# A change to a kernel

A Trainium2 kernel in raw Bass. Each change is traced through the code before it is run; then its result is given, and at the end why.

## The inputs

From the reference program:

~~~python
D_MODEL = 2048
BATCH = 1
SEQ = 256
DEPTH = 1
DILATED_GROUPS = ((128, 1), (512, 4), (2048, 16))
N_ATTN_GROUPS = len(DILATED_GROUPS)
HEADS_PER_GROUP = 4
HEAD_DIM = 128
N_ATTN_HEADS = N_ATTN_GROUPS * HEADS_PER_GROUP
QKV_W = N_ATTN_HEADS * HEAD_DIM
ATTN_OUT = HEADS_PER_GROUP * HEAD_DIM
REL_BUCKETS = 32
REL_MAX_DIST = 2048
D_INNER = 2 * D_MODEL
SSM_HEAD_DIM = 64
SSM_HEADS = D_INNER // SSM_HEAD_DIM
SSM_GROUPS = 8
HEADS_PER_SSM_GROUP = SSM_HEADS // SSM_GROUPS
D_STATE = 128
CONV_K = 4
CHUNK = 128
CONV_DIM = D_INNER + 2 * SSM_GROUPS * D_STATE
D_FF = ((8 * D_MODEL // 3 + 255) // 256) * 256
SPLITS = (QKV_W, QKV_W, QKV_W, D_INNER, CONV_DIM, SSM_HEADS, D_MODEL, D_MODEL)
N_IN = sum(SPLITS)
EPS = 1e-6
BRANCH_WIDTH = D_MODEL // 2
N_BRANCH = 3
PLE_DIM = 256
NORM_EPS = 1e-6
LRU_BLOCK = 64
LRU_BLOCKS = BRANCH_WIDTH // LRU_BLOCK
CONV_WIDTH = 4
LRU_C = 8.0
NSA_HEADS = BRANCH_WIDTH // HEAD_DIM
NSA_KV_HEADS = 2
CMP_BLOCK = 32
CMP_STRIDE = 16
def setup_inputs(seed=0):
    out = dict(first_inputs(seed))
    for name, value in second_inputs(seed + 1).items():
        if name != "x":
            out[name + "_2"] = value
    return out
def setup_inputs(seed=0):
    import zlib
    import numpy as np
    out = dict(_drawn_inputs(seed))
    spreads = {}
    factors = {'b_mod': 3.621,
     'conv_b': 8.0,
     'd_skip': 4.404,
     'ssm_norm_w': 3.161,
     'conv_b_2': 2.744,
     'lru_ba_2': 52.161,
     'lru_bx_2': 22.084,
     'cmp_pos_2': 8.0,
     'nsa_q_gain_2': 8.0,
     'nsa_k_gain_2': 8.0,
     'fox_q_gain_2': 8.0,
     'fox_k_gain_2': 8.0}
    for name, (base, spread) in spreads.items():
        noise = np.random.default_rng([zlib.crc32(name.encode()), seed]).standard_normal(out[name].shape)
        drawn = base * np.exp(spread * noise) if base else spread * noise
        out[name] = jnp.asarray(drawn.astype(out[name].dtype))
    for name, factor in factors.items():
        out[name] = (out[name] * factor).astype(out[name].dtype)
    return out
~~~

## The kernel

This version passes the check below. Parts that the changes do not touch are left out, as marked.

~~~python
from contextlib import ExitStack
import numpy as np
import concourse.bass as bass
from concourse import mybir
F32 = mybir.dt.float32
F32R = mybir.dt.float32r
ALU = mybir.AluOpType
ACT = mybir.ActivationFunctionType
AX = mybir.AxisListType
P = 128
S = 256
D = 2048
# ... lines 13 to 19 left out
PHASES = [
    ("ple", 2, 8), ("qs", 12, 12), ("qkv", 24, 24), ("dt", 1, 1), ("gs", 16, 16),
    ("ssm0", 40, 40), ("sp0", 16, 16), ("ssm1", 40, 40), ("sp1", 16, 16),
    ("ap", 4, 8), ("ga", 16, 16), ("wo", 16, 16),
    ("fi", 88, 88), ("fo", 64, 16),
    ("lx", 8, 8), ("bf", 1, 0), ("lg", 8, 8), ("nq", 28, 20), ("bra", 24, 32),
    ("ng", 8, 8), ("fx", 24, 24), ("brb", 24, 32), ("fg", 8, 8), ("brc", 24, 32),
    ("w2", 16, 16), ("pg", 16, 16),
]
C0, E0 = {}, {}
_c = _e = 0
for _n, _k, _r in PHASES:
    C0[_n], E0[_n] = _c, _e
    _c, _e = _c + _k, _e + _r
CHUNKS = _c
KFO = 11
NFO = 64
NQT = [8, 9, 10, 11] + list(range(8)) + list(range(12, 20))
ZAFTER = (8, 9, 11, 12, 14, 15, 17, 18)
NQ = []
for _n, _t in enumerate(NQT):
    NQ.append(("tile", _n))
    NQ += [("hidden", _j) for _j, _a in enumerate(ZAFTER) if _a == _n + 1]
WHOLE = [C0["bf"]] + [C0["nq"] + _p for _p, (_kind, _) in enumerate(NQ) if _kind == "hidden"]
def halved(c):
    return c + 1 - sum(w <= c for w in WHOLE)
CST = [
    ("c", 16), ("bmod", 96), ("n1", 16), ("n2", 16), ("fin", 16), ("cw", 48 * 4), ("cb", 48),
    ("dtb", 1), ("alog", 1), ("dsk", 32), ("ssmn", 32), ("rel", 12),
    ("b2", 125), ("cw2", 32), ("cb2", 8), ("ba", 8), ("bx", 8), ("lam", 8), ("pos", 64),
# ... lines 50 to 64 left out
def first_and_second_block(nc, w16, w11, wm, cst_d, onehot, xt, pt, wab, cw2, out):
    ctx = ExitStack()
    with ctx:
# ... lines 68 to 72 left out
        def sem(name):
            return ctx.enter_context(nc.semaphore(name))
# ... lines 75 to 96 left out
        def C(name, a=0, n=1):
            return cst[:, CO[name] + a:CO[name] + a + n]
        def Cd(name, a):
            return cst[:, CO[name] + a:CO[name] + a + 1]
        ident = C("ident", 0, 128)
# ... lines 102 to 119 left out
        qkv = sb("qkv", [P, 36, S], W)
# ... lines 121 to 191 left out
        nk = sb("nk", [P, 20, S], R2)
# ... lines 193 to 205 left out
        fx = sb("fx", [P, 24, S], R2)
# ... lines 207 to 225 left out
        used = sem("used")
        evac = sem("evac")
        summed = sem("summed")
# ... lines 229 to 262 left out
        xdd_ok, s0_mm, s0_ev = sem("xdd_ok"), sem("s0_mm"), sem("s0_ev")
        y_sc, y_h = sem("y_scaled"), sem("y_high")
        y_mm, y_ev, sq_ok = sem("y_mm"), sem("y_ev"), sem("sq_ok")
        sq_sum = sem("squares_added")
        ssq_mm, ssq_v, ssq_r, grp = sem("ssq_mm"), sem("ssq_v"), sem("ssq_r"), sem("grp_done")
        gs_st, gs_in = sem("gs_st"), [sem("gs_in0"), sem("gs_in1")]
        x1_st, x2_in = sem("x1_st"), sem("x2_in")
        x1_q = [sem(f"x1_quarter{n}") for n in range(4)]
        x1_in = [sem(f"x1_in{n}") for n in range(4)]
        accs_free, u_hi, u_lo, lead_q = sem("accs_free"), sem("unnormed_high"), sem("unnormed_low"), sem("lead_quarter")
        mg_ok, hid_ok, m2_ok, x1_ok, gs_used, x1f_st = (sem(n) for n in ("mg_ok", "hid_ok", "m2_ok", "x1_ok", "gs_used", "x1f_st"))
        pad_ok = sem("pad_ok")
        out_ok, out_st = sem("out_ok"), sem("out_st")
        uc_ok, wab_in, lru_mm, lru_g, lru_s, lru_e, lru_w, lru_q, lru_y = (sem("lru_" + n) for n in (
            "conv", "weights", "mm", "gates", "silu", "exps", "squares", "roots", "y"))
        lam_x = sem("lam")
        yb_ok = sem("yb_ok")
# ... lines 280 to 285 stand in the diff
        hct_mm, hct_ev = sem("hidden_turned"), sem("hidden_moved")
        hid_ev = sem("hidden_parts_taken")
        tm_free = sem("tm_free")
        p_ok, p_land, h_ok = sem("p_ok"), sem("p_land"), sem("h_ok")
        e_sq, e_st, e_in = sem("squares"), sem("e_stored"), sem("e_loaded")
        SH0, _p = {}, 0
        for name, n in (("fi", 44), ("pg", 16)):
            SH0[name] = _p
            _p += n
        NMOD1 = 8
        YB = (3, 4, 0, 1)
        XT = (1, 5, 3, 4)
        B2, _b = {}, 0
        for name, n in (("lx", 8), ("lg", 8), ("mga", 16), ("bf", 1), ("nq", 20), ("ng", 8), ("mgb", 16),
                        ("fx", 24), ("fg", 8), ("mgc", 16)):
            B2[name] = _b
            _b += n
        NSA_N = [4, 6, 8, 10, 12, 16]
        BATCH = [(kind, 4 * g, q) for g in range(2) for q in (1, 0) for kind in range(3)]
        BATCH += [(3, 4 * g, q) for g in range(2) for q in (1, 0)]
        NSA_B = 12
        RIDES = {b: [2 * b + 2, 2 * b + 3] for b in range(11)} | {11: []}
        RIDES |= {NSA_B + b: [4 * b + n for n in range(4)] for b in range(4)}
# ... lines 309 to 315 stand in the diff
            for i in range(r):
                lead, t = name in LEADS and i < 4, i - 4 if name in LEADS and 4 <= i < 7 else None
                triple = t is not None
                conv = name[:3] == "ssm" and i % 10 < 6
                by_dve = lead or conv or name in SUMS or name[:2] == "br" and i % 4 >= 2
                _n[by_dve] += 1
                e = len(FREED)
                if lead or name in ("sp0", "sp1") and i == 2:
                    REGION.append((2 + i, 0))
                elif triple:
                    REGION.append(((e + 1) % 2 if t == 0 else E0[name] % 2, 1 if t == 2 else 0))
                else:
                    REGION.append((e % 2, 0))
                SHARED.append(1 if t == 1 else 0)
                WIDE.append(conv or name in SUMS and not triple and not lead)
                FREED.append((by_dve, _n[by_dve]))
        QBANKS = (pw[:, 1, :], pw[:, 2, :], accp[:, 0, :], accp[:, 1, :], pw[:, 3, :], pw[:, 4, :])
        QACC = [b[:, wide(h, S)] for b in QBANKS for h in range(2)]
        def acc_of(e):
            bank, half = REGION[e]
            if bank >= 2:
                return pw[:, bank - 2, :]
            return accp[:, bank, :] if WIDE[e] else accp[:, bank, half * S:half * S + S]
        def out_of(n):
            by_dve, count = FREED[n - 1]
            return (summed if by_dve else evac), count
# ... lines 342 to 345 left out
        for n0, c0, k, per in ((8, C0["qkv"] + 2, 20, 1.1), (13, C0["ssm0"] + 11, 4, 10), (14, C0["sp0"] + 4, 8, 1.4), (16, C0["sp1"] + 4, 8, 1.4), (18, C0["ga"] + 2, 4, 3),
                               (19, C0["wo"] + 2, 4, 2), (20, C0["fi"] + 10, 16, 4)):
            for i in range(k):
                MPIECE.setdefault(c0 + int(i * per), []).append(int(4 * n0) + i)
        MWAIT = {C0["ssm0"] + 3: (dt_ev, 1), C0["sp0"] + 3: (grp, 5), C0["sp1"] + 3: (grp, 9), C0["fi"] + 3: (used, 2 * C0["fi"])}
        MDVE = {c - 2: ms for c, ms in MPIECE.items()}
        MLAST = {m // 4: c for c, ms in MDVE.items() for m in ms if m % 4 == 3}
        MLAST[13] = C0["sp0"] + 2
# ... lines 354 to 372 left out
        def _(sp):
# ... lines 374 to 387 left out
            def load(c):
                if c >= 4:
                    sp.wait_ge(used, 2 * (c - 4) + 2)
                if C0["fo"] <= c < C0["lx"]:
                    n = c - C0["fo"]
                    sp.dma_start(raw[:, c % 4, 0:KFO, :], w11[n:n + 1].rearrange("a p k n -> p (a k) n")).then_inc(raw_in[c % 4], 16)
                else:
                    n = c if c < C0["fo"] else c - NFO
# ... lines 396 to 408 left out
            for c in range(C0["qkv"], CHUNKS):
# ... lines 410 to 423 left out
        def _(pe):
            def chunk(c, e, rhs, nk=16, start=True, stop=True, after=None):
                if start:
                    pe.wait_ge(*out_of(after or e - 1))
                pe.wait_ge(lo_done, halved(c))
                for k in range(nk):
                    x2 = rhs(k)
                    wh, wl = whi[:, c % 4, k, :], wlo[:, c % 4, k, :]
                    first, last = start and k == 0, stop and k == nk - 1
                    mm = product(acc_of(e), wh, wl, x2, first, last, WIDE[e])
                    if k == 7 or k == nk - 1:
                        mm.then_inc(used, 1)
# ... lines 436 to 450 left out
            def tile_of_eighth(n, i):
# ... lines 452 to 462 left out
                if s % 8 == 7:
                    mm.then_inc(used, 1)
            def leads(c, e, ready, hi, lo, n, rms, quarters_of=None):
                for i in range(4):
                    acc = acc_of(e + i)
                    pe.wait_ge(lo_done, halved(c + i))
                    for k in range(16):
# ... lines 470 to 477 left out
                        if k in (7, 15):
                            mm.then_inc(used, 1)
                        elif quarters_of == i and k in (3, 11):
                            mm.then_inc(lead_q, 1)
            def triple(c, e, n, after):
                pe.wait_ge(*out_of(after))
                for q in range(4):
                    pe.wait_ge(quarter_lo, 4 * (n - 1) + q + 1)
                    for i in range(3):
                        if q == 0:
                            pe.wait_ge(lo_done, halved(c + i))
                        for k in range(4 * q, 4 * q + 4):
                            wh, wl = whi[:, (c + i) % 4, k, :], wlo[:, (c + i) % 4, k, :]
                            acc = acc_of(e + i)
# ... lines 492 to 494 left out
                        if q == 3:
                            mm.then_inc(used, 2)
# ... lines 497 to 516 left out
            def halves(c, e, rhs, kts, ms=1, hs=range(2)):
                pe.wait_ge(lo_done, halved(c))
                for h in hs:
                    n = 8 // kts // ms
                    for r in range(n):
                        eh = e + (h * n + r)
                        if eh >= 2:
                            pe.wait_ge(*out_of(eh - 1))
# ... lines 525 to 530 left out
                    mm.then_inc(used, 1)
# ... lines 532 to 534 left out
            for g in range(3):
                mm = pe.matmul(pw[0:4, 1 + g, :], C("rel", 4 * g, 4)[0:33, :], oneh[0:33, g, :], start=True, stop=True)
# ... lines 537 to 549 left out
            for n in range(8):
                for i in range(24):
# ... lines 552 to 558 left out
                    if n == 0 and i == 8:
                        pe.wait_ge(*out_of(8))
# ... lines 561 to 563 left out
            for c in range(C0["qkv"], C0["gs"]):
                e = E0["qkv"] + c - C0["qkv"]
                chunk(c, e, acts, after={E0["qkv"]: E0["qs"] + 6, E0["qkv"] + 1: E0["qs"] + 8}.get(e))
                if c in MSUM:
                    mod_block(MSUM[c])
            pe.wait_ge(*out_of(E0["qs"] + 12))
# ... lines 570 to 573 left out
            for n in range(6):
                if n >= 2:
                    pe.wait_ge(tp_ev, n - 1)
                for m in range(2):
                    for t in range(2):
                        mm = pe.transpose(pw[:, 4 + n % 2, (2 * m + t) * P:(2 * m + t + 1) * P],
                                          qkv[:, 24 + 2 * n + m, t * P:(t + 1) * P], ident)
                mm.then_inc(tp_mm, 1)
            def logits(u):
                j, q = UNITS[u]
                nk = P * (q + 1)
# ... lines 585 to 587 left out
                for g in range(3):
                    mm = pe.matmul(flat[:, g * S:g * S + nk], qkv[:, 4 * g + j, q * P:(q + 1) * P],
                                   qkv[:, 12 + 4 * g + j, 0:nk], start=True, stop=True)
# ... lines 591 to 685 left out
            def opened(h):
                c0, e0 = C0[f"sp{h}"], E0[f"sp{h}"]
                for i in range(3):
                    if i < 2:
                        pe.wait_ge(*out_of(e0 + i - 1))
# ... lines 691 to 693 left out
                    for k in range(12):
                        product(acc_of(e0 + i), whi[:, (c0 + i) % 4, k, :], wlo[:, (c0 + i) % 4, k, :], ys(k), k == 0, False, True)
                pe.wait_ge(grp, 4 * h + 5)
                for i in range(3):
                    for k in range(12, 16):
                        mm = product(acc_of(e0 + i), whi[:, (c0 + i) % 4, k, :], wlo[:, (c0 + i) % 4, k, :], ys(k), False, k == 15, True)
                    mm.then_inc(used, 2)
# ... lines 701 to 721 left out
            for c in range(4):
                pe.wait_ge(lo_done, halved(C0["ap"] + c))
                for h in range(2):
                    e = E0["ap"] + 2 * c + h
                    pe.wait_ge(*out_of(e - 1))
# ... lines 727 to 731 left out
                    mm.then_inc(used, 1)
# ... lines 733 to 735 left out
            eight("wo", merged, late(merged, 15, acts_ok, 2))
            leads(C0["fi"], E0["fi"], 0, lambda k: uh2[k // 8][:, k % 8, :], lambda k: ul2[k // 8][:, k % 8, :], SW,
                  lambda: rms_summed(2, S))
            triple(C0["fi"] + 4, E0["fi"] + 4, 1, E0["fi"])
            for c in range(C0["fi"] + 7, C0["fo"]):
                chunk(c, E0["fi"] + c - C0["fi"], acts, after=E0["fi"] + 5 if c == C0["fi"] + 7 else None)
                if c in MSUM:
                    mod_block(MSUM[c])
            def down(i):
                for m in range(2):
                    for q in range(4):
# ... lines 747 to 749 left out
                        chunk(C0["fo"] + 4 * m + q + 8 * i, E0["fo"] + m + 2 * i, rhs,
                              nk=KFO, start=q == 0, stop=q == 3)
# ... lines 752 to 780 left out
            for k in range(16):
                mm = pe.matmul(pw[32 * (k % 4):32 * (k % 4) + 32, 5, 0:S], raw[:, c % 4, k, 0:32], accM[:, k, :],
                               start=k < 4, stop=k >= 12, skip_group_check=True)
                if k in (7, 15):
                    mm.then_inc(used, 1)
# ... lines 786 to 816 left out
            def hidden_parts(j, c):
# ... lines 818 to 821 left out
                for h in range(2):
# ... lines 823 to 828 left out
                    mm.then_inc(used, 1)
            for p, (kind, n) in enumerate(NQ):
                c = C0["nq"] + p
# ... lines 832 to 834 left out
                chunk(c, E0["nq"] + n, acts)
                if n == 4:
                    pe.wait_ge(zf_ok, 2)
                    for t in range(2):
                        mm = pe.transpose(pw[:, 4, t * P:(t + 1) * P], zf[:, t * P:(t + 1) * P], ident)
                    mm.then_inc(gn_mm, 1)
                if n - 2 in NSA_N:
                    head_sum(NSA_N.index(n - 2))
            pe.wait_ge(hid_ev, 2)
            pe.wait_ge(gn_ok, 1)
            for n in range(4):
                mm = pe.matmul(pw[:, 4, 30 * n:30 * n + 30], hcp[:, n // 2, n % 2 * P:n % 2 * P + P], fold[:, 0:30], start=True, stop=True)
            mm.then_inc(hct_mm, 1)
            branch_chunk("a", 0)
            pe.wait_ge(cw2_in, 16)
            pe.wait_ge(hct_ev, 1)
            for m in range(2):
                pe.matmul(pw[:, 0, 0:30], cw2s[:, 0, m, :], hc[:, 0, m, :], start=m == 0, stop=m == 1)
            for x in range(2):
                for m in range(2):
                    mm = pe.matmul(pw[0:15, 1, x * P:(x + 1) * P], hc[:, 1, m, 15 * x:15 * x + 15], cw2s[:, 1, m, :], start=m == 0, stop=m == 1)
            mm.then_inc(kc_mm, 1)
            transposes([nk[:, n, :] for n in (14, 15, 18, 19)], 6)
            head_sum(6, 30)
            branch_chunk("a", 1)
            def att_logits(b):
                kind, h0, q = BATCH[b]
                n = P * (q + 1) if kind else 15
                if b in (0, NSA_B):
                    pe.wait_ge(hn_ok, 7 if b == 0 else 15)
                    pe.wait_ge(tp_ev, 8 if b == 0 else 12)
                if b:
                    pe.wait_ge(aA, 8 + b)
                for r in range(4):
                    h = h0 + r
                    kv = h0 // 4
                    o = pw[:, r // 2, (r % 2) * S:(r % 2) * S + n]
                    qq = (fx if kind == 3 else nk)[:, h, q * P:(q + 1) * P]
                    kk = (kcT[:, 15 * kv:15 * kv + 15], nk[:, 12 + kv, 0:n], nk[:, 16 + kv, 0:n], fx[:, 8 + h, 0:n])[kind]
                    mm = pe.matmul(o, qq, kk, start=True, stop=kind != 3)
                    if kind == 3:
# ... lines 876 to 934 left out
            for c in range(25):
                if c < 24:
                    chunk(C0["fx"] + c, E0["fx"] + c, acts)
# ... lines 938 to 945 left out
                if c >= 18 and c % 2 == 0:
                    pe.wait_ge(*out_of(E0["fx"] + c))
                    transposes([fx[:, c - 2, :], fx[:, c - 1, :]], c // 2 - 1)
# ... lines 949 to 953 left out
            for n in range(24):
                branch_chunk("c", n)
            merged2 = lambda k: m2_2[:, k]
            pe.wait_ge(m2_ok, 1)
            sixteen("w2", merged2, late(merged2, 15, acts_ok, 8), {8: lambda: rms_summed(4, S, sqF[:, 0, :])})
            pe.wait_ge(h_ok, 1)
            sixteen("pg", acts, late(acts, 15, h_ok, 2))
        @block.scalar
        def _(act):
            def hi(c):
                if c >= CHUNKS or c in WHOLE:
                    return
                act.wait_ge(raw_in[c % 4], c // 4 * 16 + 16)
                if c >= 4:
                    act.wait_ge(used, 2 * (c - 4) + 2)
                k = KFO if C0["fo"] <= c < C0["lx"] else 16
# ... lines 970 to 975 stand in the diff
                act.activation(out, accp[0:rows, bank, half * S:half * S + n], func, **kw).then_inc(evac, 1)
            def root(n, o, v):
                act.wait_ge(rv, n)
                act.activation(o, v, ACT.Sqrt).then_inc(rs, 1)
            LN = {"n": 0}
            def inverse_root(o, v, t, scale=1.0, bias=None):
                kw = {} if bias is None else {"bias": bias}
                LN["n"] += 1
                act.activation(t, v, ACT.Ln, scale=scale, **kw).then_inc(ln_ok, 1)
                return LN["n"], lambda: act.activation(o, t, ACT.Exp, scale=-0.5)
            def log_root(n, o, v, t):
                act.wait_ge(rv, n)
                count, finish = inverse_root(o, v, t)
                act.wait_ge(ln_ok, count)
                finish().then_inc(rs, 1)
            def warm_root():
# ... lines 992 to 994 left out
            act.activation(cact[:, :], C("c", 0, 16), ACT.Silu).then_inc(cact_ok, 1)
            for n in range(2):
                act.activation(nudge[:, n:n + 1], C("c", n, 1), ACT.Copy).then_inc(silu_d, 1)
            act.activation(nudge[:, 2:3], C("c"), ACT.Copy).then_inc(s0_ev, 1)
# ... lines 999 to 1017 left out
            def embed_take(c, h):
                act.wait_ge(used, 2 * (C0["ple"] + c) + h + 1)
# ... lines 1020 to 1039 left out
            act.wait_ge(*out_of(8))
            hi(C0["qkv"])
            for g in range(3):
                act.wait_ge(used, 2 * C0["qkv"] - 2 + g)
                for i in range(4 * g, 4 * g + 4):
                    act.activation(qkv[:, i, :], QACC[i], ACT.Copy).then_inc(evac, 1)
                if g == 0:
                    hi(C0["qkv"] + 1)
            for c in range(C0["qkv"], C0["dt"]):
                split_hi(c + 1)
                j = c - C0["qkv"] - 2
# ... lines 1051 to 1061 left out
            act.activation(aneg[0:64, :], C("alog")[0:64, :], ACT.Exp).then_inc(spe, 1)
            def gs_take(c):
# ... lines 1064 to 1066 left out
                take(C0["gs"] + c, E0["gs"] + c, gsb[:, c % 8, :], ACT.Sigmoid)
                if c % 4 == 3:
                    n = c // 4
                    act.wait_ge(*out_of(E0["gs"] + c + 1))
# ... lines 1071 to 1080 left out
            def bias(u):
                j, q = UNITS[u]
                nk = P * (q + 1)
                src = bass.AP(tensor=bw_d.tensor, offset=bw_d.offset + j * P * 1536 + 255 - P * q,
                              ap=[[1535, P], [512, 3], [1, nk]])
                act.dma_start(biasT[:, u % 2, :, 0:nk], src).then_inc(bias_in[u % 2], 16)
            gs_take(1)
            act.wait_ge(brow_st, 80)
            bias(0)
            bias(1)
# ... lines 1091 to 1094 left out
            for u in range(8):
                j, q = UNITS[u]
                act.wait_ge(aA, u + 1)
                if u + 2 < 8:
                    bias(u + 2)
                act.activation(lgt[:, u % 2, 0:3, 0:P * (q + 1)], lgt[:, u % 2, 0:3, 0:P * (q + 1)], ACT.Exp,
                               bias=nmx[:, u % 2, 0:1], accum_out=sums[:, u % 2, 0:1]).then_inc(aX, 1)
# ... lines 1102 to 1111 left out
            def group(i, h, gg):
# ... lines 1113 to 1117 left out
                for j in range(10):
# ... lines 1119 to 1127 left out
                    if j == 2:
# ... lines 1129 to 1131 left out
                        for r in range(8):
                            for t in range(2):
                                act.activation(dec[:, r, t, :], acb[:, r, t, :], ACT.Relu, scale=-1.0, bias=acn[:, t, one(g * 8 + r)])
# ... lines 1135 to 1147 left out
                    else:
                        if j == 6:
                            act.wait_ge(grp, g + 1)
                        take(c, e, sz[:, j - 6, :], ACT.Silu)
# ... lines 1152 to 1158 left out
            def shape(e, buf, func, **kw):
                act.wait_ge(*out_of(e + 1))
# ... lines 1161 to 1173 left out
            for c in range(4):
                split_hi(C0["ap"] + c + 1)
                for h in range(2):
                    act.wait_ge(used, 2 * (C0["ap"] + c) + h + 1)
# ... lines 1178 to 1180 left out
            act.wait_ge(used, 2 * C0["ga"])
# ... lines 1182 to 1189 left out
            for i in range(4):
# ... lines 1191 to 1193 left out
                for j in range(4 * i, 4 * i + 4):
# ... lines 1195 to 1197 left out
                    take(C0["ga"] + j, E0["ga"] + j, tm[:, j % 4, :], ACT.Sigmoid)
# ... lines 1199 to 1201 left out
            def unnormed(j):
                act.wait_ge(*out_of(E0["wo"] + j + 1))
                act.activation(sqw[:, j % 2, :], x1[:, j, :], ACT.Square)
                act.activation(uh2[j // 8][:, j % 8, 0:S], x1[:, j, :], ACT.Copy, scale=gain2[:, one(j)]).then_inc(u_hi, 1)
            for j in range(16):
                split_hi(C0["wo"] + j + 1)
                if j:
                    unnormed(j - 1)
            hi(C0["fi"] + 2)
# ... lines 1211 to 1214 left out
            hi(C0["fi"] + 3)
            log_root(2, rstd[:, :], xq[:, 1, :], xq[:, 0, :])
            for n in range(4, 8):
                hi(C0["fi"] + n)
                hi_quarter(n, nx)
            for j in range(2 * FF_T):
                if j >= 6:
                    split_hi(C0["fi"] + j + 1)
                if j % 2 == 0:
                    if j < 4:
                        shape(E0["fi"] + j, tf[:, j, :], ACT.Silu, bias=spl[:, 1 + j:2 + j])
                    else:
                        shape(E0["fi"] + j, tf[:, j % 4, :], ACT.Silu)
# ... lines 1228 to 1232 left out
            def out_tile(n):
                act.wait_ge(*out_of(E0["fo"] + n + 1))
# ... lines 1235 to 1240 left out
            for n in range(16):
                if n < 14:
                    x1_tile(n + 2)
                for q in range(4):
                    split_hi(C0["fo"] + 4 * n + q + 1)
# ... lines 1246 to 1259 left out
            def branch_take(ph, n):
                split_hi(C0["br" + ph] + n + 1)
                if n % 3 < 2:
                    m = n // 3 * 2 + n % 3
                    if m >= 4:
                        act.wait_ge(*out_of(E0["br" + ph] + (m - 4) // 2 * 4 + 2 + m % 2 + 1))
# ... lines 1266 to 1269 left out
                    take(C0["br" + ph] + n, E0["br" + ph] + n // 3 * 4 + n % 3, tm2[:, m % 4, :], ACT.Sigmoid,
                         bias=C("b2", B2["mg" + ph] + m))
            def gate_take(ph, t):
                split_hi(C0[ph] + t + 1)
                done = 8 if ph == "fg" else 0
                if t == 0:
                    act.wait_ge(*out_of(E0["brb" if ph == "fg" else "bra"] + 32))
                if t >= 4:
                    act.wait_ge(yb_ok, done + t - 3)
                take(C0[ph] + t, E0[ph] + t, tm2[:, t % 4, :], ACT.Silu, bias=C("b2", B2[ph] + t))
            act.wait_ge(pad_ok, 1)
            act.dma_start(wabs[:, :, :, :], wab[:, 0:4]).then_inc(wab_in, 16)
            for j in range(4, 8):
# ... lines 1283 to 1285 left out
                take(C0["lx"] + j, E0["lx"] + j, ub2[:, j % 4, 3:259], ACT.Identity, bias=Cd("b2", B2["lx"] + j))
# ... lines 1287 to 1291 left out
            for j in range(8):
# ... lines 1293 to 1296 left out
                if j == 0:
                    act.wait_ge(used, 2 * C0["bf"] + 2)
                    act.activation(gate_parts[:, :], pw[:, 5, 0:S], ACT.Copy).then_inc(gate_ev, 1)
                take(c, e, gl[:, j, :], ACT.Identity, bias=C("b2", B2["lg"] + j))
                if j == 2:
                    act.wait_ge(gate_mm, 1)
                    act.activation(zf[:, :], pw[:, 5, S:2 * S], ACT.Identity, bias=C("b2", B2["bf"])).then_inc(zf_ok, 1)
                if j == 5:
                    lru_root(0)
                if j % 4 == 1:
# ... lines 1307 to 1309 left out
                    for t in range(4):
                        act.activation(lr[:, t, :], pw[:, t, 0:S], ACT.Sigmoid, bias=C("ba", 4 * i + t))
                        ins = act.activation(li[:, t, :], pw[:, t, S:2 * S], ACT.Sigmoid, bias=C("bx", 4 * i + t))
# ... lines 1313 to 1316 left out
                if j % 4 == 3:
                    act.wait_ge(lru_g, i + 1)
                    act.wait_ge(*out_of(e + 1))
# ... lines 1320 to 1329 left out
            def head_root(n, o, v, t, cols):
# ... lines 1331 to 1334 left out
                act.activation(v, pw[:, 5, 0:cols], ACT.Identity, scale=1.0 / P, bias=spl[:, 7:8]).then_inc(hv, 1)
                act.wait_ge(ln_ok, count)
                finish().then_inc(hr, 1)
            two = lambda t, n: t[:, n:n + 2, :].rearrange("p k n -> p (k n)")
            for p, (kind, n) in enumerate(NQ):
                c = C0["nq"] + p
                hi(c + 2)
                if kind == "hidden":
                    if n % 4 == 3:
                        act.wait_ge(used, 2 * c + 2)
                        act.activation(hcp[:, n // 4, :], pw[:, n // 4, 0:256], ACT.Copy).then_inc(hid_ev, 1)
                    continue
                if n - 3 in NSA_N:
                    head_root(NSA_N.index(n - 3), hr_[:, :], hv_[:, :], he_[:, :], 512)
                if n - 2 in NSA_N:
                    if n - 2 == NSA_N[0]:
                        act.wait_ge(lru_y, 1)
                    act.wait_ge(*out_of(E0["nq"] + n))
# ... lines 1353 to 1359 stand in the diff
            act.wait_ge(hct_mm, 1)
            act.activation(hc[:, :, :, :].rearrange("p x m n -> p (x m n)"), pw[:, 4, 0:120], ACT.Silu).then_inc(hct_ev, 1)
            branch_take("a", 0)
            def copy_out(n, dst):
                act.wait_ge(tp_mm, n + 1)
                act.activation(dst.rearrange("p t m d -> p m t d"),
                               pw[:, 2 + n % 2, :].rearrange("p (m t d) -> p m t d", m=2, t=2), ACT.Copy).then_inc(tp_ev, 1)
            act.wait_ge(kc_mm, 1)
            act.activation(kcT[:, :], pw[:, 0, 0:30], ACT.Copy)
            act.activation(kcs[:, 0, :], pw[:, 0, 0:30], ACT.Square).then_inc(hq, 1)
            act.activation(vcn[:, :, :].rearrange("p a n -> p (a n)"), pw[0:15, 1, 0:256], ACT.Copy).then_inc(kc_ev, 1)
            for n in range(2):
                copy_out(6 + n, vn2[:, :, 2 * n:2 * n + 2, :])
            head_root(6, kcs[:, 1, :], kcs[:, 3, :], kcs[:, 2, :], 30)
            branch_take("a", 1)
            def attention(b0, b1, ph):
                for b in range(b0, b1):
# ... lines 1377 to 1380 left out
                    for r in range(4):
                        kw = {"accum_out": sums[:, b % 2, r:r + 1]} if kind else {}
                        ins = act.activation(l[:, r, 0:n], l[:, r, 0:n], ACT.Exp, bias=nmx[:, b % 2, r:r + 1], **kw)
# ... lines 1384 to 1395 left out
                                   ACT.Copy).then_inc(aC, 1)
            attention(0, NSA_B, "a")
            for t in range(1, 8):
                gate_take("ng", t)
                if t == 2:
                    act.wait_ge(spx, 2)
                    act.activation(sft[32:40, 1, :], sft[32:40, 0, :], ACT.Exp, scale=-1.0).then_inc(spe, 1)
            split_hi(C0["fx"] + 1)
            act.wait_ge(yb_ok, 8)
            for c in range(25):
                if 0 < c < 24:
                    split_hi(C0["fx"] + c + 1)
                if 3 <= c < 19 and c % 2:
                    head_root(7 + (c - 3) // 2, hr_[:, :], hv_[:, :], he_[:, :], 512)
                if 2 <= c < 18 and c % 2 == 0:
                    act.wait_ge(*out_of(E0["fx"] + c))
                    head_squares(6 + c // 2, two(fx, c - 2))
# ... lines 1413 to 1419 stand in the diff
                branch_take("b", n)
            for t in range(8):
                gate_take("fg", t)
            act.wait_ge(yb_ok, 16)
            act.wait_ge(x1f_st, 256)
            act.dma_start(x2T[:, :, :].rearrange("p k n -> p (k n)"), x1f_d).then_inc(x2_in, 16)
            for n in range(24):
                branch_take("c", n)
            act.wait_ge(acts_ok, 8)
            act.dma_start(eT[:, :, :].rearrange("p k n -> p (k n)"), e_d).then_inc(e_in, 16)
            for j in range(16):
                split_hi(C0["w2"] + j + 1)
                if j == 3:
                    act.wait_ge(e_in, 16)
                    act.activation(sqF[:, :, :], eT[:, :, :], ACT.Square).then_inc(e_sq, 1)
                if j == 10:
                    root(5, rstd[:, :], sqF[:, 0, :])
            for j in range(16):
                split_hi(C0["pg"] + j + 1)
                shape(E0["pg"] + j, tm2[:, j % 4, :], ACT.Sigmoid)
        @block.vector
        def _(dve):
            def lo(c):
# ... lines 1443 to 1445 left out
                k = KFO if C0["fo"] <= c < C0["lx"] else 16
# ... lines 1447 to 1450 left out
            def add(c, e, out):
                dve.wait_ge(used, 2 * c + 2)
                dve.tensor_reduce(out, acc_of(e).rearrange("p (a n) -> p n a", a=2), AX.X, ALU.add).then_inc(summed, 1)
            def add_scaled(c, e, out, scale):
                dve.wait_ge(used, 2 * c + 2)
                dve.scalar_tensor_tensor(out, accp[:, e % 2, 0:S], scale, out, ALU.mult, ALU.add)
                dve.drain()
                return dve.scalar_tensor_tensor(out, accp[:, e % 2, S:2 * S], scale, out, ALU.mult, ALU.add).then_inc(summed, 1)
            def add_onto(c, e, out):
                dve.wait_ge(used, 2 * c + 2)
                dve.tensor_tensor(out, acc_of(e)[:, 0:S], out, ALU.add)
                dve.drain()
                return dve.tensor_tensor(out, acc_of(e)[:, S:2 * S], out, ALU.add).then_inc(summed, 1)
# ... lines 1464 to 1501 left out
            def mod_finish(n):
                dve.wait_ge(mod_mm, n + 1)
                b = MORDER[n]
                if n < 8:
                    pairs = lambda t: t.rearrange("p (a n) -> p a n", a=2)
                    dve.tensor_tensor(pairs(modT[:, 0:32])[:, :, 2 * n:2 * n + 2], pairs(mod_sums(n)[:, 0:4]),
                                      pairs(C("bmod", 0, 32))[:, :, 2 * n:2 * n + 2], ALU.add).then_inc(mod_ok, 1)
                    return
                dve.tensor_tensor(modT[:, 4 * b:4 * b + 4], mod_sums(n)[:, 0:4], C("bmod", 4 * b, 4), ALU.add).then_inc(mod_ok, 1)
# ... lines 1511 to 1550 left out
            def modulate(n):
                t = slice(2 * n, 2 * n + 2)
                dve.drain()
                dve.scalar_tensor_tensor(gain1[:, t], modT[:, 16 + 2 * n:18 + 2 * n], 1.0, C("n1", 2 * n, 2), ALU.add, ALU.mult)
# ... lines 1555 to 1614 left out
            lo(C0["qkv"])
            lo(C0["qkv"] + 1)
            for c in range(C0["qkv"], C0["dt"]):
                split_lo(c + 1)
                ride(c)
                e = E0["qkv"] + c - C0["qkv"]
                add(c, e, qkv[:, 12 + c - C0["qkv"], :])
            split_lo(C0["gs"])
            dve.wait_ge(used, 2 * C0["dt"] + 2)
            dve.tensor_reduce(dtr[:, :], accp[0:64, 0, :].rearrange("p (a n) -> p n a", a=2), AX.X, ALU.add).then_inc(summed, 1)
            dve.drain()
            dve.tensor_scalar(dtr[:, :], dtr[:, :], C("dtb")[0:64, :], None, ALU.add)
            dve.drain()
            dve.wait_ge(*out_of(E0["gs"]))
# ... lines 1629 to 1640 left out
            def biased(u):
                j, q = UNITS[u]
                nk = P * (q + 1)
# ... lines 1644 to 1647 left out
                flat = pw[:, 0:2, :].rearrange("p b n -> p (b n)")[:, 0:768].rearrange("p (g n) -> p g n", g=3)[:, :, 0:nk]
                l = lgt[:, u % 2, 0:3, 0:nk]
                dve.scalar_tensor_tensor(l, flat, ATT_SCALE, biasT[:, u % 2, :, 0:nk], ALU.mult, ALU.add)
# ... lines 1651 to 1706 left out
            def group(i, h, gg):
# ... lines 1708 to 1727 left out
                for j in range(10):
# ... lines 1729 to 1742 left out
                    if j == 3:
                        dve.wait_ge(cb_mm, g + 1)
                        dve.tensor_tensor(cbm[:, :, :], pw[:, 0, 0:S].rearrange("p (t n) -> p t n", t=2),
                                          C("tri01", 0, 128).rearrange("p (a n) -> p a n", a=1).to_broadcast([P, 2, P]), ALU.mult)
# ... lines 1747 to 1766 left out
                dve.wait_ge(*out_of((E0[ph] + 10 * gg + 9 + 20 * i) + 1))
# ... lines 1768 to 1801 left out
            dve.tensor_scalar(lcon[:, 0, :], C("lam", 0, 8), -1.0, None, ALU.mult)
# ... lines 1803 to 1809 left out
            def gate_a(m):
                dve.wait_ge(*out_of(E0["ga"] + m + 1))
# ... lines 1812 to 1829 left out
            def scale_shift(h, t):
                dve.scalar_tensor_tensor(gain2[:, t], modT[:, 64 + t.start:64 + t.stop], 1.0, C("n2", t.start, t.stop - t.start), ALU.add, ALU.mult)
# ... lines 1832 to 1846 left out
            for j in range(16):
                c, e = C0["wo"] + j, E0["wo"] + j
# ... lines 1849 to 1863 left out
            lo(C0["fi"] + 2)
# ... lines 1865 to 1867 left out
            lo(C0["fi"] + 3)
# ... lines 1869 to 1885 left out
            lo(C0["fi"] + 4)
            low_fi(0)
            normed_fi(1)
            lo(C0["fi"] + 5)
            low_fi(1)
            lo(C0["fi"] + 6)
# ... lines 1892 to 1894 left out
            lo(C0["fi"] + 7)
            low_fi(3)
            for j in range(4):
                a = acc_of(E0["fi"] + j)
                dve.wait_ge(used, 2 * (C0["fi"] + j) + 2)
                dve.tensor_tensor(tf[:, j, :], a[:, 0:S], rstd[:, :], ALU.mult)
                dve.tensor_reduce(spl[:, 1 + j:2 + j], a[:, S:S + 2], AX.X, ALU.add).then_inc(summed, 1)
            dve.drain().then_inc(acts_ok, 1)
            def hidden(f):
                dve.wait_ge(shaped, SH0["fi"] + f + 1)
# ... lines 1905 to 1914 left out
            for j in range(2 * FF_T):
                c, e = C0["fi"] + j, E0["fi"] + j
# ... lines 1917 to 1923 left out
                elif j >= 4:
                    bank, half = REGION[e]
                    dve.wait_ge(used, 2 * (c + SHARED[e]) + 2)
                    dve.tensor_copy(tf[:, j % 4, :], accp[:, bank, wide(half, S)]).then_inc(summed, 1)
# ... lines 1928 to 1933 left out
            dve.tensor_tensor(lcon[:, 0:2, :].rearrange("p a k -> p (a k)"), C("fin", 0, 16), C("ln2", 0, 16), ALU.mult)
# ... lines 1935 to 1940 left out
            for n in range(16):
                for q in range(4):
                    c = C0["fo"] + 4 * n + q
# ... lines 1944 to 1948 left out
                add_scaled(c, E0["fo"] + n, xr[:, n % 4, :], modT[:, 80 + n:81 + n])
# ... lines 1950 to 1971 left out
            def lead_out(j):
                dve.wait_ge(used, 2 * (C0["lx"] + j) + 2)
                u = ub2[:, j, 3:259]
                dve.tensor_tensor(u, acc_of(E0["lx"] + j)[:, 0:S], rstd[:, :], ALU.mult).then_inc(summed, 1)
                dve.drain()
                dve.tensor_scalar(u, u, Cd("b2", B2["lx"] + j), None, ALU.add)
# ... lines 1978 to 1980 left out
            def normed(m):
                dve.drain()
                if m % 2:
                    dve.wait_ge(used, 2 * (C0["lx"] + 3) + m // 2 + 1)
# ... lines 1985 to 2052 left out
            lo(C0["lg"] + 1)
            for j in range(8):
                lo(C0["lg"] + j + 2)
                if j < 2:
                    for t in (4 + 2 * j, 5 + 2 * j):
                        dve.wait_ge(*out_of(E0["lx"] + t + 1))
                        conv2(t)
                if j == 1:
                    dve.drain().then_inc(uc_ok, 1)
                if j == 3:
                    lru_gated(0)
                    dve.wait_ge(rs, 4)
                    newton(root3[:, :], v3, tmp)
                if j == 4:
                    lru_weight(0)
                if j == 6:
                    lru_scan(0)
# ... lines 2070 to 2075 stand in the diff
                    for h in range(2):
                        m = n // 3 * 2 + h
                        e = E0["br" + ph] + n // 3 * 4 + 2 + h
                        o = accM[:, m, :] if ph == "a" else t3[:, h, :]
                        dve.wait_ge(*out_of(e - 1))
                        dve.wait_ge(used, 2 * (C0["br" + ph] + n) + h + 1)
                        dve.tensor_tensor(o, acc_of(e), tm2[:, m % 4, :], ALU.mult).then_inc(summed, 1)
                        if ph != "a":
                            dve.drain()
                            dve.tensor_tensor(o if ph == "c" else accM[:, m, :], o, accM[:, m, :], ALU.add)
                        if ph == "c":
                            dve.drain()
                            ins = pair(m2_hi[:, m, :], m2_lo[:, m, :], o)
                            if m == 14:
                                ins.then_inc(m2_ok, 1)
            f = slice(32, 40)
            dve.tensor_scalar(nudge[:, :], cst[:, CO["ident"] + 32:CO["ident"] + 40], -1.0, None, ALU.mult)
            dve.tensor_scalar(C("gnq"), C("gnq"), ATT_SCALE, None, ALU.mult)
            dve.tensor_scalar(C("gfq"), C("gfq"), ATT_SCALE, None, ALU.mult)
# ... lines 2095 to 2100 left out
            def block_tokens():
                for x in range(2):
                    for v in range(2):
                        src = nk[:, 8 + 2 * x + v, :].rearrange("p (c t) -> p t c", t=16)
                        for r in range(2):
                            dve.tensor_tensor(kp[:, x, 16 * r:16 * r + 16, 15 * v:15 * v + 15], src[:, :, r:r + 15],
                                              C("pos", 32 * x + 16 * r, 16).rearrange("p (t a) -> p t a", a=1).to_broadcast([P, 16, 15]),
# ... lines 2108 to 2110 left out
            for p, (kind, n) in enumerate(NQ):
                split_lo(C0["nq"] + p + 1)
# ... lines 2113 to 2116 left out
                if n == 1:
                    lru_weight(1)
                if n == 3:
                    lru_scan(1)
                if n == 4:
                    lru_out(1, (0, 1))
                if n == 5:
                    lru_out(1, (2, 3))
                    dve.drain().then_inc(acts_ok, 1)
                if n - 3 in NSA_N:
                    i = NSA_N.index(n - 3)
                    head_norm(i, two(nk, NQT[n - 3]), C("gnq") if i < 4 else C("gnk"))
                if n == 5:
                    dve.wait_ge(gn_mm, 1)
                    dve.tensor_copy(gn[:, :, :], pw[:, 4, 0:S].rearrange("p (t n) -> p t n", t=2)[:, :, 0:24]).then_inc(gn_ok, 1)
                if n == 6:
# ... lines 2133 to 2138 stand in the diff
            newton(kcs[:, 1, :], kcs[:, 3, :], kcs[:, 4, :])
            dve.scalar_tensor_tensor(kcT[:, :], kcT[:, :], C("gnk"), kcs[:, 1, :], ALU.mult, ALU.mult)
            dve.drain().then_inc(hn_ok, 1)
            branch_post("a", 1)
            def att_bias(b):
                kind, h0, q = BATCH[b]
                n = P * (q + 1) if kind else 15
                dve.wait_ge(aL, 8 + b + 1)
                if b % 100 and b not in (NSA_B, NSA_B + 1) and b >= 2:
                    dve.wait_ge(aT, 8 + b - 1)
                l = (lg3 if kind == 3 else lg2)[:, b % 2, :, 0:n]
                flat = pw[:, 0:2, :].rearrange("p b (r n) -> p (b r) n", r=2)[:, :, 0:n]
                mask = (C("tri", 0, 256) if q else C("tri", 128, 128)) if kind else C("cmask", 15 * q, 15)
                if kind == 3:
                    for r in range(4):
                        dve.scalar_tensor_tensor(l[:, r, :], flat[:, r, :], cn[:, q, h0 + r:h0 + r + 1], mask, ALU.add, ALU.add)
# ... lines 2155 to 2160 left out
            def att_scale(b):
# ... lines 2162 to 2166 left out
                if kind == 0:
                    dve.tensor_tensor(l, l, C("cmask", 30 + 15 * q, 15).rearrange("p (a n) -> p a n", a=1).to_broadcast([P, 4, 15]), ALU.mult)
# ... lines 2169 to 2181 left out
            def att_moved(b):
# ... lines 2183 to 2186 left out
                dve.tensor_copy((fx if kind == 3 else nk)[:, h0:h0 + 4, q * P:(q + 1) * P],
                                pw[:, 4, :].rearrange("p (r n) -> p r n", r=4)).then_inc(aF, 1)
            def gated(ph, src, t):
                dve.wait_ge(*out_of(E0[ph] + t + 1))
# ... lines 2191 to 2218 left out
            for t in range(8):
# ... lines 2220 to 2223 left out
                    dve.drain()
                    softplus(zf[f, :], [sft[f, k, :] for k in (0, 1, 2, 3)], sft[f, 4, :], 4, cut=True)
                gated("ng", nk, t)
                if t == 3:
                    softplus(zf[f, :], [sft[f, k, :] for k in (0, 1, 2, 3)], sft[f, 4, :], 4, cut=False)
                if t == 5:
                    dve.tensor_scalar(sft[f, 4, :], sft[f, 4, :], -1.0, None, ALU.mult)
                    dve.memset(sft[f, 0, :], 1.0)
                    dve.drain()
                    dve.tensor_tensor_scan(zf[f, :], sft[f, 0, :], sft[f, 4, :], 0.0, ALU.mult, ALU.add)
                    dve.drain().then_inc(zf_ok, 1)
            for c in range(24):
                split_lo(C0["fx"] + c + 1)
                if c == 3:
                    dve.wait_ge(gn_mm, 2)
                    dve.tensor_copy(cn[:, :, :], pw[:, 4, 0:S].rearrange("p (t n) -> p t n", t=2)[:, :, 32:40]).then_inc(gn_ok, 1)
# ... lines 2240 to 2245 stand in the diff
            for t in range(8):
                split_lo(C0["fg"] + t + 1)
                gated("fg", fx, t)
            for n in range(24):
                branch_post("c", n)
                if n == 2:
                    dve.wait_ge(x2_in, 16)
                if n % 3 == 2:
                    for k in range(n // 3 * 2, n // 3 * 2 + 2):
                        dve.scalar_tensor_tensor(x2T[:, k, :], x2T[:, k, :], C("fin", k), root3[:, :], ALU.mult, ALU.mult)
            dve.drain().then_inc(acts_ok, 1)
            for j in range(16):
                c, e = C0["w2"] + j, E0["w2"] + j
                split_lo(c + 1)
                if j == 5:
                    dve.wait_ge(e_sq, 2)
# ... lines 2262 to 2274 left out
            def finish(m):
                o = t3[:, m % 2, :]
                dve.scalar_tensor_tensor(o, eT[:, m, :], C("pleg", m), rstd[:, :], ALU.mult, ALU.mult)
                dve.wait_ge(shaped, SH0["pg"] + m + 1)
# ... lines 2279 to 2284 left out
            for j in range(16):
                c, e = C0["pg"] + j, E0["pg"] + j
# ... lines 2287 to 2320 left out
def pack(a):
# ... lines 2322 to 2338 left out
    w2 = f("w_in_2")[0]
    b2 = f("b_in_2")[0]
    o2, at2 = {}, 0
    for name, n in (("lx", 1024), ("lg", 1024), ("q", 1024), ("kv", 1536), ("bg", 24), ("ng", 1024),
                    ("fx", 3072), ("ff", 8), ("fg", 1024), ("mg", 6144)):
# ... lines 2344 to 2354 left out
    def merged(b):
        gate, proj = tiles(w2[:, mg[b]]), branch(b)
        return np.stack([gate[0::2], gate[1::2], proj[:, None]], 1).reshape(24, 1, P, 16, P)
    hidden = f("cmp_w1_2")[0].reshape(8, 8, P, 256).transpose(0, 2, 1, 3).reshape(8, 1, P, 16, P)
    nq = np.concatenate([tiles(w2[:, o2["q"]]), tiles(w2[:, o2["kv"]])])
    chunks += [tiles(w2[:, o2["lx"]]), tiles(gates(w2, 24)), tiles(w2[:, o2["lg"]]),
                np.stack([nq[NQT[n]] if kind == "tile" else hidden[n] for kind, n in NQ]), merged(0),
               tiles(w2[:, o2["ng"]]), tiles(w2[:, o2["fx"]]), merged(1),
               tiles(w2[:, o2["fg"]]), merged(2),
# ... lines 2364 to 2385 left out
    order = [b2[o2["lx"]], b2[o2["lg"]], b2[mg[0]], gates(b2, 32), b2[o2["q"]], b2[o2["kv"]], b2[o2["ng"]],
             b2[mg[1]], b2[o2["fx"]], b2[o2["fg"]], b2[mg[2]]]
    put("b2", per_tile(np.concatenate(order)))
# ... lines 2389 to 2427 left out
~~~

## The check

Each version is built for the chip and then run in the instruction-level simulator with its race detector on. The run must end, and the outputs must be finite and agree with the reference within bounds. A version can fail by a data race, a semaphore race, a deadlock, NaN or inf, wrong values, a read of memory that it has not written, or a refusal by the build. The simulator fills memory that was never written with NaN and refuses most reads of bytes that still belong to an earlier tile.

## Change 1, to the kernel above

~~~diff
--- before.py
+++ after.py
@@ -280,6 +280,7 @@
         gate_ev, gate_mm, spread_ok = sem("gate_parts_taken"), sem("gates_summed"), sem("spread_ok")
         zf_ok, gn_mm, gn_ok = sem("zf_ok"), sem("gn_mm"), sem("gn_ok")
         kp_ok, cw2_in, kc_mm, kc_ev = sem("kp_ok"), sem("cw2_in"), sem("kc_mm"), sem("kc_ev")
+        half_ok = sem("low_half_taken")
         hq, hm, hv, hr = sem("head_squares"), sem("head_sum"), sem("head_recip"), sem("head_root")
         hn_ok = sem("head_normed")
         ln_ok = sem("logs_taken")
@@ -309,7 +310,7 @@
         CLOSED = [n for n, b in enumerate(BATCH) if b[0] >= 2]
         UNITS = [(j, q) for j in range(4) for q in (1, 0)]
         GS = [[3 + 2 * u, 4 + 2 * u] if u < 5 else [8 + u] for u in range(8)]
-        SUMS = ("qkv", "dt", "sp0", "sp1", "wo", "fi", "fo", "w2", "pg")
+        SUMS = ("qkv", "dt", "sp0", "sp1", "wo", "fi", "fo", "nq", "fx", "w2", "pg")
         LEADS = ("lx", "fi")
         FREED, WIDE, REGION, SHARED, _n = [], [], [], [], {True: 0, False: 0}
         for name, _, r in PHASES:
@@ -970,6 +971,9 @@
                 act.activation(whi[:, c % 4, 0:k, :], raw[:, c % 4, 0:k, :], ACT.Copy).then_inc(hi_done, 1)
             def split_hi(c):
                 hi(c + 1)
+            def take_low(c, e, out, bias):
+                act.wait_ge(used, 2 * c + 2)
+                act.activation(out, acc_of(e)[:, S:2 * S], ACT.Identity, bias=bias).then_inc(half_ok, 1)
             def take(c, e, out, func=ACT.Copy, n=S, rows=P, **kw):
                 act.wait_ge(used, 2 * (c + SHARED[e]) + 2)
                 bank, half = REGION[e]
@@ -1353,7 +1357,7 @@
                     head_squares(NSA_N.index(n - 2), two(nk, NQT[n - 2]))
                 if n == 16:
                     act.wait_ge(lru_y, 2)
-                take(c, E0["nq"] + n, nk[:, NQT[n], :], ACT.Identity, bias=C("b2", B2["nq"] + NQT[n]))
+                take_low(c, E0["nq"] + n, nk[:, NQT[n], :], C("b2", B2["nq"] + NQT[n]))
                 if n == 1:
                     lru_root(1)
             act.dma_start(cw2s[:, :, :, :], cw2).then_inc(cw2_in, 16)
@@ -1413,7 +1417,7 @@
                 if c >= 19 and c % 2:
                     copy_out(8 + (c - 19) // 2, vn3[:, :, c - 19:c - 17, :])
                 if c < 24:
-                    take(C0["fx"] + c, E0["fx"] + c, fx[:, c, :], ACT.Identity, bias=C("b2", B2["fx"] + c))
+                    take_low(C0["fx"] + c, E0["fx"] + c, fx[:, c, :], C("b2", B2["fx"] + c))
             copy_out(11, vn3[:, :, 6:8, :])
             attention(NSA_B, len(BATCH), "b")
             for n in range(16, 24):
@@ -2070,6 +2074,9 @@
                 if j == 7:
                     lru_gated(1)
                     lru_out(0, (0, 1))
+            def add_high(n, e, out):
+                dve.wait_ge(half_ok, n + 1)
+                dve.tensor_tensor(out, acc_of(e)[:, 0:S], out, ALU.add).then_inc(summed, 1)
             def branch_post(ph, n):
                 split_lo(C0["br" + ph] + n + 1)
                 if n % 3 == 2:
@@ -2133,6 +2140,8 @@
                     dve.tensor_reduce(fold[:, :], ident.rearrange("p (g i) -> p i g", g=4), AX.X, ALU.add)
                     dve.wait_ge(*out_of(E0["nq"] + 4))
                     block_tokens().then_inc(kp_ok, 1)
+                add_high(n, E0["nq"] + n, nk[:, NQT[n], :])
+            dve.drain()
             branch_post("a", 0)
             dve.wait_ge(kc_ev, 1)
             dve.wait_ge(hr, 7)
@@ -2240,6 +2249,8 @@
                 if 3 <= c < 19 and c % 2:
                     n = (c - 3) // 2
                     head_norm(7 + n, two(fx, 2 * n), C("gfq") if n < 4 else C("gfk"))
+                add_high(20 + c, E0["fx"] + c, fx[:, c, :])
+            dve.drain()
             attention(NSA_B, len(BATCH), "b")
             for n in range(17, 24):
                 branch_post("b", n)
~~~

### Trace

1. Hunks in order.
 - (a) New semaphore `half_ok`.
 - (b) `SUMS` gains "nq" and "fx": their entries get `by_dve` True and `WIDE` True, so `FREED` names `summed`, and `acc_of` gives a full 512-column bank `accp[:, e % 2, :]`.
 - (c) New ACT helper `take_low`: reads columns S:2S, adds the bias, increments `half_ok`.
 - (d) nq: `take` becomes `take_low` into `nk[:, NQT[n], :]`.
 - (e) fx: the same into `fx[:, c, :]`.
 - (f) New DVE helper `add_high`: waits for `half_ok`, adds columns 0:S in place, increments `summed`.
 - (g) nq DVE loop: `add_high` last in each trip, then a drain.
 - (h) fx DVE loop: `add_high(20 + c, ...)`, then a drain.

2. Do the counts still agree? `_n[by_dve]` now gives 20 nq and 24 fx entries to `summed`. Each is matched by one `.then_inc(summed, 1)` in `add_high`, and `take_low` no longer touches `evac`. The DVE order is the nq loop, then branch a, ng (whose entries are evacuated by ACT), the fx loop, then branch b, which is the order of `E0`. The printed waits on these entries go through `out_of` and move with `FREED`. `half_ok` reaches 1..20 in nq; fx waits for 20+c+1, so c=0 waits for 21 and c=23 for 44, which ACT gives in that order. The counts are consistent.

3. Banks and regions. For nq and fx `REGION` stays `(e % 2, 0)`. PE chunk e waits `out_of(e-1)`, that is entry e-2, the previous user of the same bank. Tile n=2 waits for the `summed` of n=0, and that comes after ACT's read, because `add_high` waits `half_ok`. ACT and DVE therefore read one bank in turn, and PE cannot write it meanwhile. The Trainium skill's PSUM page requires that separation per bank and quadrant; `dve.wait_ge(half_ok, n + 1)` provides it. At fx c=0 the previous two entries belong to ng, read by ACT, and `out_of(E0["fx"]-1)` covers the older one.

4. Operands. `add_high` has one PSUM input and one SBUF input and an SBUF output: legal on VectorE, which may take one tensor from PSUM. `take_low` is an Identity activation with a [P,1] bias, as `take` was. The wide form of `product` is used with `acts` in "qkv" and "pg" as well, so the rhs shape exists. Both halves are written before they are read, since ACT waits `used` 2c+2.

5. Could the new DVE-to-PE dependence deadlock?
 - nq n=5: DVE waits `gn_mm` 1 before `add_high(5)`. PE sends it after chunk 4, which needs the sum of tile 2: already done.
 - n=6: `out_of(E0["nq"] + 4)` is tile 3's sum, issued at trip 3 by DVE itself.
 - n=7: `head_norm` for pair 4,5 needs PE's `head_sum` after chunk 6, which needs the sum of tile 4; ACT's squares at n=6 wait for the sum of tile 5. Both precede.
 - n=19: `head_norm` for pair 16,17 needs `head_sum` after chunk 18, which needs the sum of tile 16. Done.
 - fx c=3: DVE waits `gn_mm` 2 and a head root. The PE places for those (lines 938 to 945) are left out. PE can go as far as chunk 4 at that point. Nothing printed shows a cycle.

6. Readers of `nk` in the loop. ACT's `head_squares` at trip n waits `out_of(E0["nq"] + n)`, tile n-1's sum, so a pair is complete. `block_tokens` waits for tile 3's sum before reading slots 8..11. `head_norm` follows a root that ACT took after those waits. These hold with the new writer.

7. Readers of `fx`. `transposes([fx[:, c - 2, :], fx[:, c - 1, :]], ...)` stands behind `pe.wait_ge(*out_of(E0["fx"] + c))`. At c=24 that is the sum of tile 23. It now means DVE's add, as needed. ACT's squares there have the same kind of wait.

8. Readers of `nk` after the loop: PE runs `transposes([nk[:, n, :] for n in (14, 15, 18, 19)], 6)`. Slot 19 is tile n=19, the last one. Its final writer was ACT's `take`; now ACT's `take_low(19)` writes it and then DVE's `add_high(19)` rewrites it in place. What orders PE after that add?
 - PE's waits from tile 19's chunk on: `hid_ev` 2 (ACT); `gn_ok` 1 (DVE, at trip 5); those in `branch_chunk("a", 0)`; `cw2_in`; `hct_ev` 1.
 - `branch_chunk("a", 0)` uses entry `E0["bra"]`; by `chunk` its wait is `out_of(E0["bra"] - 1)`, `FREED[E0["bra"] - 2]`, which is tile 18, not 19.
 - `lo_done` for chunk bra+0: `lo(qkv)`, `lo(qkv+1)` and then `split_lo(c+1)` for c = qkv show that `split_lo(c)` is `lo(c+1)`. So `lo` of bra+0 is issued at p=26 and that of bra+1 at p=27, both before `add_high(19)`. Only `branch_post("a", 0)` splits bra+2 after it.
 - `hct_ev` is incremented by ACT after `take_low(19)` and after `hct_mm`. That used to cover slot 19, whose writer was ACT, earlier in the same FIFO. ACT takes no wait on `summed` for tile 19 between `take_low(19)` and the `hct_ev` activation; its only new signal there is `half_ok`, which starts DVE's add rather than follows it.

9. Could something else carry the order? `cw2_in` is an ACT-issued DMA after the loop: same chain. `hn_ok` 7 comes after DVE's drain, but PE waits for it only in `att_logits(0)`, later. `head_sum(6, 30)` and `branch_chunk("a", 1)`, whose chunk would wait `out_of(E0["bra"])`, tile 19's sum, both come after the transposes. The bodies of `transposes` and `branch_chunk` are left out. The fx caller puts its source wait outside `transposes`, which suggests the helper has none for its source, and its copies out are signalled by ACT's `tp_ev`. On the printed lines, the read of `nk[:, 19, :]` by PE and its write by `add_high(19)` have no order.

10. Which other slots of that call are exposed? Slots 14 and 15 are tiles 14 and 15 and slot 18 is tile 18, all covered by the tile-18 sum that chunk bra+0 waits for. Only slot 19 is open. In time PE runs a whole 16-k chunk and the compressed matmuls first, so the add would usually be finished and the values right; a race detector working on semaphore order still sees a pair that nothing orders.

11. DVE neighbours. `add_high(n)` overwrites what ACT wrote, ordered by `half_ok`. The drains precede `branch_post` and `attention`. Between trips, later DVE readers go through a semaphore. Nothing else opens here.

12. Weighing. Counts, banks, operands and the fx readers close. The unclosed place is the transpose of the last nq tile: its ordering came through ACT's `hct_ev`, while its last writer is now DVE. No deadlock or wrong value is visible ahead of it. The forecast is a data race on `nk[:, 19, :]` between VectorE's add and TensorE's transpose; the residual doubt is a wait hidden in the omitted helpers.

Verdict before the run: it fails with a data race (chance of passing: 13 in 100).

### Result

The version failed with a data race.

~~~text
RaceCondition: Single-core race (core 0)
READ(nk_158) without proper synchronization with prior op WRITE(nk_158) which is DVE instruction #2116, but this READ is only synchronized with DVE instructions through #2110.
Prior Instruction I-31210 : DVE TensorTensor wait:S[low_half_taken]>=20 out=[dt.float32@nk_158_set+4864:[[5120, 128], [1, 256]]] in=[dt.float32@accp_set:[[1024, 128], [1, 256]], dt.float32@nk_158_set+4864:[[5120, 128], [1, 256]]] op=AluOpType.add  update:S[summed]++1
Current Instruction I-16920 :  PE Matmult out=[dt.float32@pw_set+1792:[[3072, 128], [1, 128]]] in=[dt.float32@cst_53_set+767:[[1339, 128], [1, 128]], dt.float32@nk_158_set+4864:[[5120, 128], [1, 128]]] start_tensor_calc=True stop_tensor_calc=True is_transpose=True tile_size=(128, 128) tile_position=(0, 0) 
~~~

## Trying a fix

Step 8 found it: offset 4864 is 19 × 256, slot 19; DVE #2116 is `add_high(19)`, whose `low_half_taken` wait is 20. PE's transpose is synchronized only through #2110. It needs tile 19's `summed` count, `out_of(E0["nq"] + 20)`, directly before `transposes`, as the fx caller does.

~~~diff
--- before.py
+++ after.py
@@ -856,4 +856,5 @@
                     mm = pe.matmul(pw[0:15, 1, x * P:(x + 1) * P], hc[:, 1, m, 15 * x:15 * x + 15], cw2s[:, 1, m, :], start=m == 0, stop=m == 1)
             mm.then_inc(kc_mm, 1)
+            pe.wait_ge(*out_of(E0["nq"] + 20))
             transposes([nk[:, n, :] for n in (14, 15, 18, 19)], 6)
             head_sum(6, 30)
~~~

`out_of(E0["nq"] + 20)` names entry 19, so PE waits for the add that the message names and, by DVE's own order, for every earlier nq sum. `add_high(19)` needs tile 19's chunk and ACT's low half, both issued before this point, so no cycle appears. DVE's next `summed` increment needs a later branch chunk. The remaining risk is a second fault in left-out readers of `nk` or `fx`. Chance of passing: 86 in 100.

The patched version passed the check.

The pass confirms that PE lacked only an order after DVE's last nq sum; the patched version was not run on a chip. The patch cures the fault: the wait counts the increment on that add itself, and both wide sums stay. It gives up one possible overlap: the transposes of slots 14, 15 and 18, already ordered, now also wait for tile 19. The same pass shows no further fault in `nk` or `fx` under this check.

## Why change 1 failed

A read must be ordered after the last write of its bytes, whichever engine makes it. Before the change ACT's `take` was that write for slot 19, and ACT's later `hct_ev` increment, for which PE waits, carried the order.

The rule comes from the message, and the Trainium skill's architecture page agrees: engines run independently, and unsynchronized access to one memory is a real hazard. A chip could therefore transpose a stale or half-updated tile, although PE's intervening matmuls probably let the add finish first; not run.

The trace in hindsight. The forecast was right, and by the right cause. Step 8 decided it, by setting PE's waits against the new last writer of the slot. Steps 8 and 9 leaned on the unprinted bodies of `transposes` and `branch_chunk`; the message settles that neither holds a covering wait before the read. The fx `gn_mm` and head-root places in step 5 were also unseen. The patched version's pass shows no deadlock there.

To carry over. When a tile's final write moves from one engine to another, check that each reader is ordered after the new last write, by its own wait, through a chain of waits, or, for a reader on the writing engine itself, by an explicit drain. Look hardest at readers after the loop, whose order came indirectly through a later signal of the old engine.
